# A change to a kernel

A Trainium2 kernel in Tile for eight cores. Each change is traced through the code before it is run; then its result is given, and at the end why.

## The inputs

From the reference program:

~~~python
D_MODEL = 1024
BATCH = 1
SEQ = 1024
DEPTH = 2
N_A_LAYERS = DEPTH // 2
N_B_LAYERS = DEPTH - N_A_LAYERS
RET_HEADS = 4
RET_QK_DIM = 256
RET_V_DIM = 512
RET_WIDTH = RET_HEADS * RET_V_DIM
RET_QK_WIDTH = RET_HEADS * RET_QK_DIM
RET_CHUNK = 128
ROPE_BASE = 10000.0
SB_HEADS = 8
SB_QK_DIM = 128
SB_V_DIM = 256
SB_QK_WIDTH = SB_HEADS * SB_QK_DIM
SB_WIDTH = SB_HEADS * SB_V_DIM
SB_BLOCK = 128
EPS = 1e-6
kernel_name = "yoco_retention_stickbreaking_hybrid"
_drawn_inputs = setup_float32
def setup_float32(seed: int = 0) -> dict:
    key = jax.random.key(0)
    ks = jax.random.split(key, 12)
    d = D_MODEL
    ret_in_cols = 2 * RET_QK_WIDTH + 2 * RET_WIDTH
    sb_in_cols = SB_QK_WIDTH + SB_WIDTH
    kv_cols = SB_QK_WIDTH + SB_WIDTH
    def gain(k, shape):
        return 1.0 + 0.02 * jax.random.normal(k, shape, jnp.float32)
    def dense(k, shape, fan_in):
        return jax.random.normal(k, shape, jnp.float32) * (fan_in ** -0.5)
    return {
        "x": jax.random.normal(ks[0], (BATCH, SEQ, d), jnp.float32),
        "ret_norm_pre": gain(ks[1], (N_A_LAYERS, d)),
        "ret_w_in": dense(ks[2], (N_A_LAYERS, d, ret_in_cols), d),
        "ret_w_out": dense(ks[3], (N_A_LAYERS, RET_WIDTH, d), RET_WIDTH),
        "ret_norm_post": gain(ks[4], (N_A_LAYERS, d)),
        "kv_norm": gain(ks[5], (d,)),
        "w_kv": dense(ks[6], (d, kv_cols), d),
        "sb_norm_pre": gain(ks[7], (N_B_LAYERS, d)),
        "sb_w_in": dense(ks[8], (N_B_LAYERS, d, sb_in_cols), d),
        "sb_w_out": dense(ks[9], (N_B_LAYERS, SB_WIDTH, d), SB_WIDTH),
        "sb_norm_post": gain(ks[10], (N_B_LAYERS, d)),
    }
def setup_float32(seed=0):
    import zlib
    import numpy as np
    out = dict(_drawn_inputs(seed))
    spreads = {}
    factors = {'ret_norm_post': 3.309, 'kv_norm': 4.223, 'sb_norm_pre': 4.375, 'sb_norm_post': 5.052}
    for name, (base, spread) in spreads.items():
        noise = np.random.default_rng([zlib.crc32(name.encode()), seed]).standard_normal(out[name].shape)
        drawn = base * np.exp(spread * noise) if base else spread * noise
        out[name] = __import__('jax').numpy.asarray(drawn.astype(out[name].dtype))
    for name, factor in factors.items():
        out[name] = (out[name] * factor).astype(out[name].dtype)
    return out
def setup_inputs():
    return {k: jnp.asarray(v).astype(jnp.bfloat16) for k, v in setup_float32(0).items()}
~~~

## The kernel

This version passes the check below. Lines that stand in the diff are not repeated here, as marked.

~~~python
import math
import numpy as np
import concourse.bass as bass
from concourse import mybir
from concourse.libnrt import (
    TRN2_NUM_CORES_PER_NODE,
    PhysicalAddress,
    get_dma_mask_from_physical,
    logical_to_physical_core_id,
)
from concourse.kernels.custom_comms.operand import DstId, remote_transfer
AF = mybir.ActivationFunctionType
ALU = mybir.AluOpType
BF = mybir.dt.bfloat16
F32 = mybir.dt.float32
F16 = mybir.dt.float16
ET = mybir.EngineType
GROUPS = [list(range(8))]
EPS = 1e-6
def _h(a):
    return np.ascontiguousarray(a).astype(np.float16)
def input_shard_spec():
    return {}
def p2p(arm, sem, moves):
    c = arm.logical % 8
    me = arm.pa.phys
    todo = []
    for n, (d, src, dst) in enumerate(moves(c)):
        to = logical_to_physical_core_id(arm.logical - c + d, arm.node_id_4, trn_type="TRN2")
        todo.append((bin(get_dma_mask_from_physical(me, to)).count("1"), n, to, src, dst))
    each = 16 // len(todo)
    if sum(t[0] < 16 for t in todo) * each > 8:
        each //= 2
    taken, out = 0, []
    for _, _, to, src, dst in sorted(todo, key=lambda t: t[:2]):
        free = get_dma_mask_from_physical(me, to) & ~taken
        mask = sum(1 << e for e in [e for e in range(16) if free >> e & 1][:each])
        taken |= mask
        pa = PhysicalAddress.from_phys(to)
        out.append(remote_transfer(dst_ids=[DstId(rid=pa.rid, pnc=pa.pnc)], dma_engine_mask=mask, remote_sem=sem, src=src, dst=dst))
    return out
def kernel(tc, ins, outs):
    nc = tc.nc
    x_d = ins["x"][0]
    w_in = ins["ret_w_in"][0].rearrange("(k p) n -> p k n", p=128)
    w_out = ins["ret_w_out"][0].rearrange("(k p) n -> p k n", p=128)
    w_kv = ins["w_kv"].rearrange("(k p) n -> p k n", p=128)
    s_in = ins["sb_w_in"][0].rearrange("(k p) n -> p k n", p=128)
    inv = (1.0 / (10000.0 ** (np.arange(128, dtype=np.float32) / 128.0))).astype(np.float32)
    eye = np.eye(128, dtype=np.float32)
    jj, ii = np.meshgrid(np.arange(128), np.arange(128), indexing="ij")
# ... lines 52 to 58 stand in the diff
        pos = (128 * (2 * np.arange(4)[:, None] + par) + np.arange(128)[None, :]).reshape(-1)
        ang = inv[:, None] * pos[None, :].astype(np.float32)
        tab[c, :, 0] = 0.25 * np.cos(ang)
        tab[c, :, 1] = 0.25 * np.sin(ang)
        lg = np.log1p(-(2.0 ** (-5.0 - hd)))
        for n, shift in enumerate((0, 128 * (2 * par - 1))):
            dd = (256 * np.arange(4)[:, None] + shift + np.arange(128)[None, :]).reshape(1, -1) - np.arange(128)[:, None]
            tab[c, :, 2 + n] = np.where(dd >= 0, np.exp(lg * np.maximum(dd, 0)), 0.0)
    tab_d = nc.inline_tensor(_h(tab), name="c_tab")
    pid = nc.sync.partition_id()
    par = (pid >> 1) & 1
    hd = ((pid >> 2) & 1) * 2 + (pid & 1)
    with (
        tc.sbuf_pool(name="cst", bufs=1) as cp,
        tc.sbuf_pool(name="big", bufs=12) as bigp,
        tc.sbuf_pool(name="wk", bufs=1) as wp,
        tc.sbuf_pool(name="rot", bufs=2) as rp,
        tc.sbuf_pool(name="sm", bufs=4) as sp,
        tc.psum_pool(name="mm", bufs=5) as mmp,
        tc.psum_pool(name="tp", bufs=3) as tpp,
        tc.manual_schedule(engines={ET.PE, ET.DVE, ET.Activation, ET.Pool, ET.SP}),
    ):
        def mm_tile():
# ... lines 82 to 90 stand in the diff
        xT = bigp.tile([128, 8, 512], F16, name="xT", tag="big")
        for b in range(4):
            nc.sync.dma_start(out=x_sb[:, b, :], in_=x_d[bass.ds(par * 128 + 256 * b, 128), :])
        nc.sync.dma_start(out=gr[1][:], in_=ins["kv_norm"].rearrange("(a p) -> a p", p=128))
        nc.sync.dma_start(out=gr[2][:], in_=ins["sb_norm_pre"][0].rearrange("(a p) -> a p", p=128))
        wqk = bigp.tile([128, 2, 8, 256], BF, name="wqk", tag="big")
        nc.sync.dma_start(out=wqk[:, 1], in_=w_in[:, :, bass.ds(hd * 256 + 1024, 256)])
        tab = wp.tile([128, 4, 512], F16, name="tab")
        nc.sync.dma_start(out=tab[:], in_=tab_d[bass.ds(pid, 1)][0])
        wv = bigp.tile([128, 8, 512], BF, name="wv", tag="big")
        nc.sync.dma_start(out=wv[:], in_=w_in[:, :, bass.ds(hd * 512 + 2048, 512)])
# ... lines 102 to 113 stand in the diff
        nc.vector.memset(mhalf[:], -0.5)
        zeros = cp.tile([128, 1], F32, name="zeros")
# ... lines 116 to 125 stand in the diff
        for _ in range(5):
            nc.tensor.matmul(wps[:], lhsT=wrm[:, 0:128], rhs=wrm[:], start=True, stop=True)
        identb = cp.tile([128, 128], BF, name="identb")
        nc.vector.tensor_copy(identb[:], ident)
        id32 = cp.tile([8, 8], F32, name="id32")
        nc.vector.tensor_copy(id32[:], cst[0:8, 0:8])
        gT = cp.tile([128, 24], F32, name="gT")
        def gain(n):
            grh = cp.tile([8, 128], F32, name=f"grh{n}")
            nc.vector.tensor_copy(grh[:], gr[n][:])
            gps = mm_tile()
            nc.tensor.matmul(gps[:, 0:8], lhsT=grh[:], rhs=id32[:], start=True, stop=True)
            nc.vector.tensor_copy(gT[:, 8 * n:8 * n + 8], gps[:, 0:8])
        ssq = cp.tile([128, 4], F32, name="ssq")
        rx = cp.tile([128, 4], F32, name="rx")
        gain(0)
        def x_square(b, eng):
            if eng == "act":
                junk = rp.tile([128, 1024], F16, name="junk")
                nc.scalar.activation(junk[:], x_sb[:, b, :], AF.Square, accum_out=ssq[:, b:b + 1])
            else:
                t2 = rp.tile([128, 1024], F16, name="junkd", tag="t2")
                nc.vector.tensor_tensor_reduce(out=t2[:], in0=x_sb[:, b, :], in1=x_sb[:, b, :], scale=1.0, scalar=0.0, op0=ALU.mult, op1=ALU.add, accum_out=ssq[:, b:b + 1])
        for b in range(4):
            s = slice(b * 128, (b + 1) * 128)
            tp = tp_tile(BF)
            for k in range(8):
                nc.tensor.transpose(tp[:, k, :], x_sb[:, b, k * 128:(k + 1) * 128], identb[:])
            nc.vector.tensor_tensor(xT[:, 0:5, s], tp[:, 0:5], gT[:, 0:5].unsqueeze(2).to_broadcast([128, 5, 128]), op=ALU.mult)
            for k in range(5, 8):
                nc.scalar.activation(xT[:, k, s], tp[:, k, :], AF.Copy, scale=gT[:, k:k + 1])
        for b in range(4):
            x_square(b, ("act", "dve")[b % 2])
        def proj(n):
            out = []
            for m in range(2):
                ps = mm_tile()
                for k in range(8):
                    nc.tensor.matmul(ps[:], lhsT=wqk[:, n, k, m * 128:(m + 1) * 128], rhs=xT[:, k, :], start=(k == 0), stop=(k == 7))
                out.append(ps)
            return out
        def rope(dst, ps):
            parts = []
            for m in range(2):
                for f in range(2):
                    a = rp.tile([128, 512], F16, name=f"r{m}{f}")
                    nc.vector.tensor_tensor(a[:], ps[m][:], csr[:, f, :], op=ALU.mult)
                    parts.append(a)
            nc.vector.tensor_tensor(dst[:, 0, :], parts[0][:], parts[3][:], op=ALU.subtract)
            nc.vector.tensor_tensor(dst[:, 1, :], parts[1][:], parts[2][:], op=ALU.add)
        for _ in range(2):
            nc.tensor.matmul(wps[:], lhsT=wrm[:, 0:128], rhs=wrm[:], start=True, stop=True)
        kps = proj(1)
        kT = [wp.tile([128, 2, 512], F16, name=f"kT{n}", tag=f"kT{n}") for n in range(2)]
        vS = [wp.tile([128, 4, 512], F16, name=f"vS{n}", tag=f"vS{n}") for n in range(2)]
        qT = wp.tile([128, 2, 512], F16, name="qT", tag="qT")
        def v_proj(b):
            ps = mm_tile()
            for k in range(8):
                nc.tensor.matmul(ps[:], lhsT=xT[:, k, b * 128:(b + 1) * 128], rhs=wv[:, k, :], start=(k == 0), stop=(k == 7))
            nc.scalar.activation(vS[0][:, b, :], ps[:], AF.Copy, scale=rx[:, b:b + 1])
        rsqrt(rx[:], ssq[:], 4, 1.0 / 1024)
        diag = wp.tile([128, 4, 128], F32, name="diag", tag="ysA")
        nc.vector.tensor_tensor(diag[:], ident.unsqueeze(1).to_broadcast([128, 4, 128]), rx[:].unsqueeze(2).to_broadcast([128, 4, 128]), op=ALU.mult)
        v_proj(0)
        rps = mm_tile()
        nc.tensor.matmul(rps[:], lhsT=ones[:], rhs=diag[:].rearrange("p a b -> p (a b)"), start=True, stop=True)
        csr = wp.tile([128, 2, 512], F32, name="csr", tag="csr")
        for m in range(2):
            nc.vector.tensor_tensor(csr[:, m, :], rps[:], tab[:, m, :], op=ALU.mult)
        rope(kT[0], kps)
        for b in range(1, 4):
            v_proj(b)
        gain(1)
        gain(2)
        with tc.collective(replica_groups=GROUPS, shared_outs=[kT[1][:], vS[1][:]], sems=3) as cc:
            passed = cc.remote_sem_update_broadcast(cc.sems[2]).ins
            for n, t in enumerate((kT, vS)):
                for arm in tc.SwitchCoreId([ET.Pool], n=TRN2_NUM_CORES_PER_NODE):
                    cc.remote_dma_fused(p2p(arm, cc.sems[n].sem, lambda c: [(c ^ 2, t[0][:], t[1][:])]))
            for n, t in enumerate((kT, vS)):
                cc.wait_inc(cc.sems[n], 16, acquire=[t[1][:]])
            cc.wait_inc(cc.sems[2], passed.remote_sem_inc(), acquire=[kT[1][:]])
        wkv = bigp.tile([128, 8, 512], BF, name="wkv", tag="big")
        nc.gpsimd.memset(wkv[0:1, 0, 0:1], 0.0)
        nc.sync.dma_start(out=wkv[:, :, 0:128], in_=s_in[:, :, bass.ds(pid * 128, 128)])
        nc.sync.dma_start(out=wkv[:, :, 128:256], in_=w_kv[:, :, bass.ds(pid * 128, 128)])
# ... lines 213 to 230 stand in the diff
            for k in range(8):
                nc.tensor.matmul(ps[:], lhsT=xT[:, k, b * 128:(b + 1) * 128], rhs=wg[:, k, :], start=(k == 0), stop=(k == 7))
                if hook and k == 4:
                    hook()
            nc.scalar.activation(sg[:, b, :], ps[:], AF.Silu, scale=rx[:, b:b + 1])
        rope(qT, proj(0))
        wkv_h = wkv[:].bitcast(F16)
        wg2_h = wg2[:].bitcast(F16)
        gate_a(0)
        for k in range(8):
            nc.scalar.activation(wkv_h[:, k, 0:128], wkv[:, k, 0:128], AF.Copy, scale=gT[:, 16 + k:17 + k])
        ST = [[wp.tile([128, (4 - j) * 128], F16, name=f"ST{n}{j}") for j in range(4)] for n in range(2)]
        for j in range(4):
            for n in range(2):
                ps = mm_tile()
                W = (4 - j) * 128
                for m in range(2):
                    nc.tensor.matmul(ps[:, 0:W], lhsT=kT[n][:, m, j * 128:(j + 1) * 128], rhs=qT[:, m, j * 128:512], start=(m == 0), stop=(m == 1))
                nc.vector.tensor_tensor(ST[n][j][:], ps[:, 0:W], tab[:, 2 + n, 0:W], op=ALU.mult)
        ogs, ogTs, gn, mvs, rstd = {}, {}, {}, {}, {}
        def retain(b):
            ps = mm_tile()
            for j in range(b + 1):
                for n in range(2):
                    nc.tensor.matmul(ps[:], lhsT=ST[n][j][:, (b - j) * 128:(b - j + 1) * 128], rhs=vS[n][:, j, :], start=(j + n == 0), stop=(j == b and n == 1))
            gn[b] = ps
        def gn_stats(b):
            st = sp.tile([128, 6], F32, name="st")
            mvs[b] = sp.tile([128, 2], F32, name="mv")
            nc.vector.bn_stats(st[:], gn[b][:])
            nc.vector.bn_aggr(mvs[b][:], st[:])
        def gn_gate(b):
            mv = mvs[b]
            ogs[b] = rp.tile([128, 512], F16, name="og", tag="r01")
            nc.vector.scalar_tensor_tensor(ogs[b][:], gn[b][:], mv[:, 0:1], sg[:, b, :], op0=ALU.subtract, op1=ALU.mult)
            rstd[b] = sp.tile([128, 1], F32, name="rstd")
            rsqrt(rstd[b][:], mv[:, 1:2], 1, 1.0)
        ysn = [wp.tile([128, 2, 1024], F16, name=f"ysn{a}", tag=("ysA", "ysB")[a]) for a in range(2)]
        def og_transpose(b):
            tp = tp_tile()
            for k in range(4):
                nc.tensor.transpose(tp[:, k, :], ogs[b][:, k * 128:(k + 1) * 128], ident)
            ogTs[b] = rp.tile([128, 4, 128], F16, name="ogT", tag="r10")
            nc.scalar.copy(ogTs[b][:], tp[:, 0:4, :])
        def out_a(b, c):
            ps = mm_tile()
            for k in range(4):
                nc.tensor.matmul(ps[:], lhsT=ogTs[b][:, k, :], rhs=wo[:, k, c * 512:(c + 1) * 512], start=(k == 0), stop=(k == 3))
            o = ysn[b // 2][:, b % 2, c * 512:(c + 1) * 512]
            if c or b > 1:
# ... lines 281 to 348 stand in the diff
            return inc
        def wait_u(cc, sems, a, inc):
            for g in range(2):
                cc.wait_inc(sems[g], inc, acquire=[uA[a][:, 4 * g:4 * g + 4]])
        retain(0)
        gn_stats(0)
        gn_gate(0)
        retain(1)
        gn_stats(1)
        gate_a(1, lambda: og_transpose(0))
        gn_gate(1)
        out_a(0, 0)
        og_transpose(1)
# ... lines 362 to 376 stand in the diff
        for k in range(8):
            nc.vector.tensor_scalar(wg2_h[:, k, :], wg2[:, k, :], gT[:, 16 + k:17 + k], None, op0=ALU.mult)
# ... lines 379 to 411 stand in the diff
        v2 = wp.tile([128, 8, 256], F16, name="v2", tag="vS0")
        def proj_b(a, parts):
            s = slice(a * 512, (a + 1) * 512)
            ps = {n: mm_tile() for n in parts}
            for k in range(8):
                for n in parts:
                    w = wkv_h[:, k, n * 128:(n + 1) * 128] if n < 2 else wg2_h[:, k, (n - 2) * 128:(n - 1) * 128]
                    nc.tensor.matmul(ps[n][:], lhsT=w, rhs=uA[a][:, k, :], start=(k == 0), stop=(k == 7))
            return ps
        def qk_b(a, ps):
            s = slice(a * 512, (a + 1) * 512)
            nc.scalar.copy(q2[:, s], ps[0][:])
            nc.scalar.copy(k2[:, s], ps[1][:])
        def gate_b(a, ps):
            s = slice(a * 512, (a + 1) * 512)
            for e in range(2):
                sig = rp.tile([128, 512], F16, name="sig", tag="r10")
                nc.scalar.activation(sig[:], ps[2 + e][:], AF.Sigmoid)
                nc.vector.tensor_tensor(sgT[:, e, s], ps[2 + e][:], sig[:], op=ALU.mult)
        def v2_proj(t):
            ps = mm_tile()
            for u in range(2):
                for k in range(8):
                    nc.tensor.matmul(ps[:, u * 256:(u + 1) * 256], lhsT=uA[t // 4][:, k, (t + u) % 4 * 128:((t + u) % 4 + 1) * 128], rhs=wkv_h[:, k, 256:512], start=(k == 0), stop=(k == 7))
            nc.scalar.copy(v2[:, t:t + 2, :], ps[:].rearrange("p (u f) -> p u f", u=2))
        scl = -1.0 / math.sqrt(128.0)
        nP, wS, oS, ysrc, wTs = {}, {}, {}, {}, {}
        ybr = [bigp.tile([128, 4, 1024], F16, name=f"ybr{a}", tag="big") for a in range(2)]
        def sb_scores(i):
            W = (i + 1) * 128
            if i in (7, 6, 5, 4, 3):
                nP[i] = bigp.tile([128, 2, 1024], F32, name="nP", tag="big")[:]
            elif i == 2:
                low = bigp.tile([128, 2, 1024], F32, name="nP", tag="big")
                nP[2], nP[1], nP[0] = low[:, :, 0:384], low[:, :, 384:640], low[:, :, 640:768]
            for lo in reversed(range(0, W, 512)):
                hi = min(lo + 512, W)
                ps = mm_tile()
                nc.tensor.matmul(ps[:, 0:hi - lo], lhsT=q2[:, i * 128:(i + 1) * 128], rhs=k2[:, lo:hi], start=True, stop=(hi != W))
                if hi == W:
                    nc.tensor.matmul(ps[:, hi - lo - 128:hi - lo], lhsT=ident, rhs=smask, start=False, stop=True)
                nc.scalar.activation(nP[i][:, 0, lo:hi], ps[:, 0:hi - lo], AF.Sigmoid, scale=scl)
        def sb_weights(i, cut=0):
            W = (i + 1) * 128
            n, P = nP[i][:, 0], nP[i][:, 1]
            rev = slice(W - 1, None, -1)
            nc.vector.tensor_tensor_scan(P[:, rev], data0=n[:, rev], data1=zeros[:].to_broadcast([128, W]), initial=1.0, op0=ALU.mult, op1=ALU.add)
            if i < 4:
                w = wp.tile([128, W], F16, name=f"w{i}", tag=f"ST0{3 - i}")
            else:
                w = rp.tile([128, 1024], F16, name="w", tag="w")
            wS[i] = w
            nc.vector.memset(w[:, W - 1:W], 0.0)
            nc.vector.tensor_tensor(w[:, cut:W - 1], P[:, cut + 1:W], P[:, cut:W - 1], op=ALU.subtract)
            if cut:
                nc.gpsimd.tensor_tensor(w[:, 0:cut], P[:, 1:cut + 1], P[:, 0:cut], op=ALU.subtract)
        def sb_transpose(i):
            w = wS[i]
            tp = tp_tile()
            for j in range(i, -1, -1):
                nc.tensor.transpose(tp[:, j, :], w[:, j * 128:(j + 1) * 128], ident)
            wTs[i] = rp.tile([128, 8, 128], F16, name="wT", tag="wT")
            nc.scalar.copy(wTs[i][:, 0:i + 1, :], tp[:, 0:i + 1, :])
        def sb_out(i):
            ps = mm_tile()
            for e in range(2):
                for j in range(i + 1):
                    nc.tensor.matmul(ps[:, e * 128:(e + 1) * 128], lhsT=v2[:, j, e * 128:(e + 1) * 128], rhs=wTs[i][:, j, :], start=(j == 0), stop=(j == i))
            oS[i] = rp.tile([128, 2, 128], F16, name="ogt")
            nc.vector.tensor_tensor(oS[i][:], ps[:, 0:256].rearrange("p (e t) -> p e t", e=2), sgT[:, :, i * 128:(i + 1) * 128], op=ALU.mult)
        def sb_y(i):
            if i in (3, 1, 7, 5):
                ysrc[i // 2] = wp.tile([128, 2, 1024], F16, name="ysrc", tag=("ysA", "ysB")[i // 2 % 2])
            ys = ysrc[i // 2]
            for c in range(2):
                ps = mm_tile()
                for e in range(2):
# ... lines 489 to 557 stand in the diff
            sb_weights(1)
            sb_transpose(2)
            sb_weights(0)
            qk = proj_b(1, (0, 1))
            sb_out(3)
            sb_out(2)
            qk_b(1, qk)
            sb_transpose(1)
            sb_transpose(0)
            sb_y(3)
            inc = send_block(3)
            sb_scores(7)
            sb_out(1)
            sb_y(2)
            send_block(2)
            sb_out(0)
            sb_y(1)
            send_block(1)
            ps = proj_b(1, (2, 3))
            sb_weights(7)
            h_rows(1)
            sb_y(0)
            send_block(0)
            send_residual(cc, cc.sems[11])
            sb_scores(6)
            gate_b(1, ps)
            sb_weights(6)
            v2_proj(4)
# ... lines 586 to 592 stand in the diff
            sb_weights(5)
            sb_transpose(6)
            sb_out(7)
            sb_weights(4)
            sb_out(6)
            sb_y(7)
            send_block(7)
            sb_transpose(5)
            sb_y(6)
            send_block(6)
            sb_out(5)
            sb_transpose(4)
            sb_y(5)
            send_block(5)
            sb_out(4)
            ps = sum_rows((7, 6))
# ... lines 609 to 612 stand in the diff
~~~

## The check

Each version is built for the chip and then run in the instruction-level simulator with its race detector on. The run must end, and the outputs must be finite and agree with the reference within bounds. A version can fail by a data race, a semaphore race, a deadlock, NaN or inf, wrong values, a read of memory that it has not written, or a refusal by the build. The simulator fills memory that was never written with NaN and refuses most reads of bytes that still belong to an earlier tile. Tile gives a tile its slot at its first write; tiles of one tag take their slots in the order in which the code first writes them, while other ready work may be reordered; a deadlock over slots is found when the kernel is built. The race detector takes semaphore waits and drains, with what follows from them, as order. Queue order serves between TensorE's matmuls and transposes, except in the row-tile case below; on another engine it does not order a compute instruction's write after an earlier compute instruction's read, whatever the distance. It also counts as data races, when nothing orders them, two engines on one PSUM bank and 32-partition quadrant, reads included; two matmuls from different row tiles of one tiling mode into one bank and quadrant; and two Pool instructions in which different Q7 cores both read or both write the same 16 partitions, the cores being counted from each operand's start partition. A wait on an engine's compute instruction covers its earlier compute instructions. Most reads of SBUF or PSUM bytes last written under another tensor's name are refused, padding included.

## Change 1, to the kernel above

~~~diff
--- before.py
+++ after.py
@@ -52,7 +52,9 @@
     sb_mask = np.where(ii >= jj, -60000.0, 0.0)
     pick = np.zeros((128, 240), np.float32)
     pick[np.arange(128), 112 + np.arange(128) % 16] = 1.0
-    cst_d = nc.inline_tensor(_h(np.concatenate([eye, sb_mask, pick], 1)), name="c_cst")
+    pick2 = np.zeros((128, 192), np.float32)
+    pick2[np.arange(128), 64 + np.arange(128) % 64] = 1.0
+    cst_d = nc.inline_tensor(_h(np.concatenate([eye, sb_mask, pick, pick2], 1)), name="c_cst")
     tab = np.zeros((8, 128, 4, 512), np.float32)
     for c in range(8):
         par, hd = c >> 1 & 1, 2 * (c >> 2) + (c & 1)
@@ -82,9 +84,9 @@
             return mmp.tile([128, 512], F32, name="mm")
         def tp_tile(dt=F16):
             return tpp.tile([128, 8, 128], dt, name="tp", tag="tp")
-        cst = cp.tile([128, 496], F16, name="cst")
+        cst = cp.tile([128, 688], F16, name="cst")
         nc.scalar.dma_start(out=cst[:], in_=cst_d[:, :])
-        ident, smask, pick = cst[:, 0:128], cst[:, 128:256], cst[:, 256:496]
+        ident, smask, pick, pick2 = cst[:, 0:128], cst[:, 128:256], cst[:, 256:496], cst[:, 496:688]
         gr = [cp.tile([8, 128], BF, name=f"gr{n}") for n in range(3)]
         nc.scalar.dma_start(out=gr[0][:], in_=ins["ret_norm_pre"][0].rearrange("(a p) -> a p", p=128))
         x_sb = bigp.tile([128, 4, 1024], BF, name="x_sb", tag="big")
@@ -102,12 +104,13 @@
         nc.sync.dma_start(out=wqk[:, 0], in_=w_in[:, :, bass.ds(hd * 256, 256)])
         wg = bigp.tile([128, 8, 512], BF, name="wg", tag="big")
         nc.sync.dma_start(out=wg[:], in_=w_in[:, :, bass.ds(hd * 512 + 4096, 512)])
-        x_own = wp.tile([128, 1024], BF, name="x_own")
+        x_own = wp.tile([128, 2, 512], BF, name="x_own")
         for a in range(2):
-            nc.sync.dma_start(out=x_own[64 * a:64 * a + 64, :], in_=x_d[bass.ds(pid * 64 + 512 * a, 64), :])
+            for cc in range(2):
+                nc.sync.dma_start(out=x_own[64 * cc:64 * cc + 64, a], in_=x_d[bass.ds(pid * 64 + 512 * a, 64), cc * 512:(cc + 1) * 512])
         wo = bigp.tile([128, 4, 1024], BF, name="wo", tag="big")
         nc.sync.dma_start(out=wo[:], in_=w_out[:, bass.ds(hd * 4, 4), :])
-        ress = [wp.tile([128, 4, 1024], BF, name=f"res{a}") for a in range(2)]
+        ress = [wp.tile([128, 8, 512], BF, name=f"res{a}") for a in range(2)]
         for a in range(2):
             nc.gpsimd.memset(ress[a][:], 0.0)
         mhalf = cp.tile([128, 8], F32, name="mhalf")
@@ -116,10 +119,17 @@
         nc.vector.memset(zeros[:], 0.0)
         ones = cp.tile([128, 128], F32, name="ones")
         nc.vector.memset(ones[:], 1.0)
-        def rsqrt(dst, ssq, n, scale, q=slice(0, 128)):
+        def rsqrt(dst, ssq, n, scale):
             tmp = sp.tile([128, 8], F32, name="rs_tmp")
-            nc.vector.tensor_scalar(tmp[q, 0:n], ssq, scale, EPS, op0=ALU.mult, op1=ALU.add)
-            nc.gpsimd.tensor_tensor(dst, tmp[q, 0:n], mhalf[q, 0:n], op=ALU.pow)
+            nc.vector.tensor_scalar(tmp[:, 0:n], ssq, scale, EPS, op0=ALU.mult, op1=ALU.add)
+            nc.gpsimd.tensor_tensor(dst, tmp[:, 0:n], mhalf[:, 0:n], op=ALU.pow)
+        g2 = cp.tile([128, 128], F32, name="g2")
+        for cc in range(2):
+            nc.gpsimd.tensor_copy(g2[:, 64 * cc:64 * cc + 64], pick2[:, 64:128])
+        def row_sums(st, n):
+            ps = mm_tile()
+            nc.tensor.matmul(ps[:, 0:n], lhsT=g2[:], rhs=st, start=True, stop=True)
+            return ps[:, 0:n]
         wrm = rp.tile([128, 512], BF, name="wrm", tag="r00")
         nc.vector.memset(wrm[:], 0.0)
         wps = mm_tile()
@@ -213,18 +223,22 @@
         nc.sync.dma_start(out=wkv[:, :, 256:512], in_=w_kv[:, :, bass.ds(pid * 256 + 1024, 256)])
         wg2 = wp.tile([128, 8, 256], BF, name="wg2")
         nc.sync.dma_start(out=wg2[:], in_=s_in[:, :, bass.ds(pid * 256 + 1024, 256)])
-        gpost = cp.tile([128, 1024], BF, name="gpost")
-        nc.sync.dma_start(out=gpost[:], in_=ins["ret_norm_post"][0:1, :].to_broadcast([128, 1024]))
+        gpost = cp.tile([128, 512], BF, name="gpost")
+        for cc in range(2):
+            nc.sync.dma_start(out=gpost[64 * cc:64 * cc + 64, :], in_=ins["ret_norm_post"][0:1, cc * 512:(cc + 1) * 512].to_broadcast([64, 512]))
         wo2 = wp.tile([128, 2, 1024], BF, name="wo2")
         nc.sync.dma_start(out=wo2[:], in_=ins["sb_w_out"][0][bass.ds(pid * 256, 256), :].rearrange("(k p) n -> p k n", p=128))
-        gpost2 = cp.tile([128, 1024], BF, name="gpost2")
-        nc.sync.dma_start(out=gpost2[:], in_=ins["sb_norm_post"][0:1, :].to_broadcast([128, 1024]))
-        own_ssq = cp.tile([128, 1], F32, name="own_ssq")
-        junk = rp.tile([128, 1024], F16, name="junk")
-        nc.scalar.activation(junk[:], x_own[:], AF.Square, accum_out=own_ssq[:])
-        own_r = cp.tile([128, 1], F32, name="own_r")
-        own_inv = cp.tile([128, 1], F32, name="own_inv")
-        xu = wp.tile([128, 1024], F16, name="xu")
+        gpost2 = cp.tile([128, 512], BF, name="gpost2")
+        for cc in range(2):
+            nc.sync.dma_start(out=gpost2[64 * cc:64 * cc + 64, :], in_=ins["sb_norm_post"][0:1, cc * 512:(cc + 1) * 512].to_broadcast([64, 512]))
+        own_sq = cp.tile([128, 2], F32, name="own_sq")
+        for a in range(2):
+            junk = rp.tile([128, 512], F16, name="junk5", tag="junk")
+            nc.scalar.activation(junk[:], x_own[:, a], AF.Square, accum_out=own_sq[:, a:a + 1])
+        own_ssq = cp.tile([128, 2], F32, name="own_ssq")
+        own_r = cp.tile([128, 2], F32, name="own_r")
+        own_inv = cp.tile([128, 2], F32, name="own_inv")
+        xu = wp.tile([128, 2, 512], F16, name="xu")
         sg = wp.tile([128, 4, 512], F16, name="sg", tag="sg")
         def gate_a(b, hook=None):
             ps = mm_tile()
@@ -281,68 +295,61 @@
                 nc.scalar.activation(o, ps[:], AF.Copy, scale=rstd[b][:])
             else:
                 nc.vector.tensor_scalar(o, ps[:], rstd[b][:], None, op0=ALU.mult)
-        yb = bigp.tile([128, 4, 1024], F16, name="yb", tag="big")
+        yb = bigp.tile([128, 2, 2, 1024], F16, name="yb", tag="big")
         uA = [bigp.tile([128, 8, 512], F16, name=f"uA{a}", tag="big") for a in range(2)]
-        yg = wp.tile([128, 1024], F16, name="yg", tag="yg")
-        h1 = wp.tile([128, 1024], F32, name="h1", tag="h1")
+        yg = wp.tile([128, 2, 512], F16, name="yg", tag="yg")
+        h1 = wp.tile([128, 2, 512], F32, name="h1", tag="h1")
         uTs = [wp.tile([128, 8, 64], F16, name=f"uT{a}") for a in range(2)]
-        st3 = cp.tile([128, 6], F32, name="st3")
-        sm = cp.tile([128, 3], F32, name="sm")
-        ry = cp.tile([128, 1], F32, name="ry")
-        hs = cp.tile([128, 2], F32, name="hs")
-        rh = cp.tile([128, 1], F32, name="rh")
-        dg = cp.tile([128, 2, 64], F16, name="dg")
         def send_rows(cc, sem, a):
             def moves(c):
                 h, pr = 2 * (c >> 2) + (c & 1), c >> 1 & 1
-                return [(4 * u + 2 * pr + s, ysn[a][64 * s:64 * s + 64, u], yb[64 * a:64 * a + 64, h]) for u in range(2) for s in range(2)]
+                at = 64 * (h & 1)
+                return [(4 * u + 2 * pr + s, ysn[a][64 * s:64 * s + 64, u], yb[at:at + 64, a, h >> 1]) for u in range(2) for s in range(2)]
             for arm in tc.SwitchCoreId([ET.Pool], n=TRN2_NUM_CORES_PER_NODE):
                 cc.remote_dma_fused(p2p(arm, sem.sem, moves))
-        ysm = {}
-        def h_sum(a, c):
-            q, s = slice(64 * a, 64 * a + 64), slice(c * 512, (c + 1) * 512)
-            t2 = rp.tile([128, 2, 512], F16, name="t2", tag="t2")
-            ysm[c] = y = rp.tile([128, 512], F16, name="ysm")
-            nc.vector.tensor_tensor(t2[q], yb[q, 0:2, s], yb[q, 2:4, s], op=ALU.add)
-            nc.vector.tensor_tensor(y[q], t2[q, 0], t2[q, 1], op=ALU.add)
-        def h_sums(a, c):
-            q, s = slice(64 * a, 64 * a + 64), slice(c * 512, (c + 1) * 512)
-            y = ysm[c]
-            junk = rp.tile([128, 1024], F16, name="junk")
-            nc.scalar.activation(junk[q, 0:512], y[q], AF.Square, accum_out=st3[q, c:c + 1])
-            nc.vector.tensor_tensor(yg[q, s], y[q], gpost[q, s], op=ALU.mult)
-            nc.scalar.activation(junk[q, 512:1024], yg[q, s], AF.Square, accum_out=st3[q, 4 + c:5 + c])
+        st3s, rys = {}, {}
+        def h_sum(a):
+            ps = mm_tile()
+            for cc in range(2):
+                for u in range(2):
+                    nc.tensor.matmul(ps[:], lhsT=pick2[:, 64 - 64 * cc:192 - 64 * cc], rhs=yb[:, a, u, cc * 512:(cc + 1) * 512], start=(cc + u == 0), stop=(cc + u == 2))
+            st3s[a] = st3 = cp.tile([128, 3], F32, name=f"st3{a}")
+            nc.vector.tensor_tensor(yg[:, a], ps[:], gpost[:], op=ALU.mult)
+            junk = rp.tile([128, 512], F16, name="junk5", tag="junk")
+            nc.scalar.activation(junk[:], ps[:], AF.Square, accum_out=st3[:, 0:1])
             j2 = rp.tile([128, 512], F16, name="j2", tag="r11")
-            nc.vector.tensor_tensor_reduce(out=j2[q], in0=yg[q, s], in1=x_own[q, s], scale=1.0, scalar=0.0, op0=ALU.mult, op1=ALU.add, accum_out=st3[q, 2 + c:3 + c])
-        def h_norm(a, hook1=None, hook2=None):
-            q = slice(64 * a, 64 * a + 64)
-            nc.vector.tensor_tensor(sm[q, 0:1], st3[q, 0:1], st3[q, 1:2], op=ALU.add)
-            rsqrt(ry[q], sm[q, 0:1], 1, 1.0 / 1024, q)
-            nc.vector.tensor_scalar(sm[q, 1:2], st3[q, 2:3], st3[q, 3:4], 2.0, op0=ALU.add, op1=ALU.mult)
-            nc.vector.tensor_tensor(sm[q, 2:3], st3[q, 4:5], st3[q, 5:6], op=ALU.add)
-            if hook1:
-                hook1()
-            nc.vector.tensor_scalar(hs[q, 0:1], sm[q, 2:3], ry[q], sm[q, 1:2], op0=ALU.mult, op1=ALU.add)
-            nc.vector.tensor_scalar(hs[q, 1:2], hs[q, 0:1], ry[q], own_ssq[q], op0=ALU.mult, op1=ALU.add)
-            rsqrt(rh[q], hs[q, 1:2], 1, 1.0 / 1024, q)
-            if hook2:
-                hook2()
-            nc.vector.tensor_scalar(dg[q, 0, :], cst[q, q], rh[q], own_inv[q], op0=ALU.mult, op1=ALU.mult)
-            nc.vector.tensor_scalar(dg[q, 1, :], cst[q, q], rh[q], ry[q], op0=ALU.mult, op1=ALU.mult)
-        def h_transpose(a):
-            q = slice(64 * a, 64 * a + 64)
-            ps = mm_tile()
-            for k in range(8):
+            nc.vector.tensor_tensor_reduce(out=j2[:], in0=yg[:, a], in1=x_own[:, a], scale=2.0, scalar=0.0, op0=ALU.mult, op1=ALU.add, accum_out=st3[:, 1:2])
+            junk = rp.tile([128, 512], F16, name="junk5", tag="junk")
+            nc.scalar.activation(junk[:], yg[:, a], AF.Square, accum_out=st3[:, 2:3])
+        def h_norm(a, hook=None):
+            ps = row_sums(st3s[a][:], 3)
+            rys[a] = ry = cp.tile([128, 1], F32, name=f"ry{a}")
+            rsqrt(ry[:], ps[:, 0:1], 1, 1.0 / 1024)
+            sm = sp.tile([128, 2], F32, name="sm")
+            nc.vector.tensor_copy(sm[:], ps[:, 1:3])
+            if hook:
+                hook()
+            hs = sp.tile([128, 2], F32, name="hs")
+            nc.vector.tensor_scalar(hs[:, 0:1], sm[:, 1:2], ry[:], sm[:, 0:1], op0=ALU.mult, op1=ALU.add)
+            nc.vector.tensor_scalar(hs[:, 1:2], hs[:, 0:1], ry[:], own_ssq[:, a:a + 1], op0=ALU.mult, op1=ALU.add)
+            rh = sp.tile([128, 1], F32, name="rh")
+            rsqrt(rh[:], hs[:, 1:2], 1, 1.0 / 1024)
+            return rh
+        def h_transpose(a, rh):
+            dg = rp.tile([128, 2, 128], F16, name="dg")
+            nc.vector.tensor_scalar(dg[:, 0, :], ident, rh[:], own_inv[:, a:a + 1], op0=ALU.mult, op1=ALU.mult)
+            nc.vector.tensor_scalar(dg[:, 1, :], ident, rh[:], rys[a][:], op0=ALU.mult, op1=ALU.mult)
+            ps = mm_tile()
+            for k in range(4):
                 b = slice(k * 128, (k + 1) * 128)
-                o = ps[:, k * 64:(k + 1) * 64]
-                nc.tensor.matmul(o, lhsT=xu[q, b], rhs=dg[q, 0, :], start=True, stop=False)
-                nc.tensor.matmul(o, lhsT=yg[q, b], rhs=dg[q, 1, :], start=False, stop=True)
+                nc.tensor.matmul(ps[:, b], lhsT=xu[:, a, b], rhs=dg[:, 0, :], start=True, stop=False)
+                nc.tensor.matmul(ps[:, b], lhsT=yg[:, a, b], rhs=dg[:, 1, :], start=False, stop=True)
+            halves = ps[:].rearrange("p (k c t) -> p c k t", k=4, c=2)
             for g in range(2):
                 ev = nc.scalar.copy if g else nc.vector.tensor_copy
-                ev(uTs[a][:, 4 * g:4 * g + 4, :], ps[:, 256 * g:256 * g + 256].rearrange("p (k t) -> p k t", k=4))
+                ev(uTs[a][:, 4 * g:4 * g + 4, :], halves[:, g])
         def h_rows(a):
-            q = slice(64 * a, 64 * a + 64)
-            nc.vector.scalar_tensor_tensor(h1[q], yg[q], ry[q], x_own[q], op0=ALU.mult, op1=ALU.add)
+            nc.vector.scalar_tensor_tensor(h1[:, a], yg[:, a], rys[a][:], x_own[:, a], op0=ALU.mult, op1=ALU.add)
         def send_u(cc, sems, a):
             for g in range(2):
                 inc = cc.remote_dma_broadcast_einops(uA[a][:, 4 * g:4 * g + 4].rearrange("p k (r t) -> p k r t", r=8), uTs[a][:, 4 * g:4 * g + 4], remote_sem=sems[g], repeat="R P k t -> S P k R t")
@@ -362,15 +369,16 @@
         out_a(0, 1)
         out_a(1, 0)
         out_a(1, 1)
-        rsqrt(own_r[:], own_ssq[:], 1, 1.0 / 1024)
+        nc.vector.tensor_copy(own_ssq[:], row_sums(own_sq[:], 2))
+        rsqrt(own_r[:], own_ssq[:], 2, 1.0 / 1024)
         nc.vector.tensor_scalar(own_inv[:], own_ssq[:], 1.0 / 1024, EPS, op0=ALU.mult, op1=ALU.add)
         nc.vector.tensor_tensor(own_inv[:], own_inv[:], own_r[:], op=ALU.mult)
-        nc.vector.tensor_scalar(xu[:], x_own[:], own_r[:], None, op0=ALU.mult)
-        with tc.collective(replica_groups=GROUPS, shared_outs=[yb[0:64]], sems=2) as cc:
+        nc.vector.tensor_tensor(xu[:], x_own[:], own_r[:].unsqueeze(2).to_broadcast([128, 2, 512]), op=ALU.mult)
+        with tc.collective(replica_groups=GROUPS, shared_outs=[yb[:, 0]], sems=2) as cc:
             passed = cc.remote_sem_update_broadcast(cc.sems[1]).ins
             send_rows(cc, cc.sems[0], 0)
-            cc.wait_inc(cc.sems[0], 16, acquire=[yb[0:64]])
-            cc.wait_inc(cc.sems[1], passed.remote_sem_inc(), acquire=[yb[0:64]])
+            cc.wait_inc(cc.sems[0], 16, acquire=[yb[:, 0]])
+            cc.wait_inc(cc.sems[1], passed.remote_sem_inc(), acquire=[yb[:, 0]])
         def fold_kv(ks):
             for k in ks:
                 nc.scalar.activation(wkv_h[:, k, 128:512], wkv[:, k, 128:512], AF.Copy, scale=gT[:, 8 + k:9 + k])
@@ -379,33 +387,32 @@
         fold_kv(range(4))
         gate_a(2)
         retain(2)
-        gate_a(3)
-        h_sum(0, 0)
-        h_sums(0, 0)
         gn_stats(2)
         gn_gate(2)
+        gate_a(3)
+        h_sum(0)
         og_transpose(2)
         retain(3)
-        h_sum(0, 1)
-        h_sums(0, 1)
+        gn_stats(3)
+        gn_gate(3)
         out_a(2, 0)
-        h_norm(0, lambda: gn_stats(3), lambda: gn_gate(3))
+        rh = h_norm(0)
         out_a(2, 1)
-        fold_kv(range(4, 8))
         og_transpose(3)
-        h_transpose(0)
+        h_transpose(0, rh)
         out_a(3, 0)
         out_a(3, 1)
+        fold_kv(range(4, 8))
         h_rows(0)
         warm = sp.tile([128, 1], F32, name="warm")
         nc.scalar.activation(warm[:], zeros[:], AF.Sigmoid)
-        with tc.collective(replica_groups=GROUPS, shared_outs=[uA[0][:, 0:4], uA[0][:, 4:8], yb[64:128]], sems=4) as cc:
+        with tc.collective(replica_groups=GROUPS, shared_outs=[uA[0][:, 0:4], uA[0][:, 4:8], yb[:, 1]], sems=4) as cc:
             passed = cc.remote_sem_update_broadcast(cc.sems[3]).ins
             inc = send_u(cc, cc.sems[0:2], 0)
             send_rows(cc, cc.sems[2], 1)
             wait_u(cc, cc.sems[0:2], 0, inc)
-            cc.wait_inc(cc.sems[2], 16, acquire=[yb[64:128]])
-            cc.wait_inc(cc.sems[3], passed.remote_sem_inc(), acquire=[yb[64:128]])
+            cc.wait_inc(cc.sems[2], 16, acquire=[yb[:, 1]])
+            cc.wait_inc(cc.sems[3], passed.remote_sem_inc(), acquire=[yb[:, 1]])
         q2 = wp.tile([128, 1024], F16, name="q2", tag="kT0")
         k2 = wp.tile([128, 1024], F16, name="k2", tag="kT1")
         sgT = wp.tile([128, 2, 1024], F16, name="sgT", tag="sg")
@@ -489,69 +496,69 @@
                     nc.tensor.matmul(ps[:], lhsT=oS[i][:, e, :], rhs=wo2[:, e, c * 512:(c + 1) * 512], start=(e == 0), stop=(e == 1))
                 ev = nc.scalar.copy if c or i < 6 else nc.vector.tensor_copy
                 ev(ys[:, i % 2, c * 512:(c + 1) * 512], ps[:])
-        hf = wp.tile([128, 1024], BF, name="hf", tag="yg")
-        outv = outs[0][0].rearrange("(i q) d -> q i d", q=128)
-        y2 = wp.tile([128, 1024], F32, name="y2", tag="csr")
-        sq = cp.tile([128, 2], F32, name="sq")
-        r2 = cp.tile([128, 1], F32, name="r2")
+        hfs = wp.tile([128, 2, 512], BF, name="hfs", tag="yg")
+        outv = outs[0][0].rearrange("(a i c p) (h f) -> a h i p c f", a=2, i=4, p=16, h=2)
         def send_block(i):
             return cc.remote_dma_broadcast_einops(ybr[i // 4][:, i % 4], ysrc[i // 2][:, i % 2], remote_sem=cc.sems[i], rearrange="R (S p) f -> S (R p) f", sizes=dict(S=8, p=16))
-        def gather(sem, blocks):
+        def gather(sem, hf, res):
             for arm in tc.SwitchCoreId([ET.Pool], n=TRN2_NUM_CORES_PER_NODE):
                 if arm.logical % 8:
                     me = DstId(rid=arm.pa.rid, pnc=arm.pa.pnc)
                     for _ in range(6):
                         cc.remote_dma_fused([remote_transfer(dst_ids=[me], dma_engine_mask=0xFFFF, remote_sem=sem)])
-                cc.remote_dma_fused(p2p(arm, sem, lambda c: [(0, hf[16 * i:16 * i + 16, :], ress[i // 4][16 * c:16 * c + 16, i % 4]) for i in blocks]))
+                cc.remote_dma_fused(p2p(arm, sem, lambda c: [(0, hf[n], res[n][:, c]) for n in range(2)]))
         def sum_rows(blocks):
             for i in blocks:
                 cc.wait_inc(cc.sems[i], inc, acquire=[ybr[i // 4][:, i % 4]])
-            ps = [mm_tile() for _ in range(2)]
-            for n, i in enumerate(blocks):
-                for c in range(2):
-                    nc.tensor.matmul(ps[c][:], lhsT=pick[:, 112 - 16 * i:240 - 16 * i], rhs=ybr[i // 4][:, i % 4, c * 512:(c + 1) * 512], start=(n == 0), stop=(n == len(blocks) - 1))
+            ps = mm_tile()
+            todo = [(i, c) for i in blocks for c in range(2)]
+            for n, (i, c) in enumerate(todo):
+                at = 64 * c + 16 * (i % 4)
+                nc.tensor.matmul(ps[:], lhsT=pick[:, 112 - at:240 - at], rhs=ybr[i // 4][:, i % 4, c * 512:(c + 1) * 512], start=(n == 0), stop=(n == len(todo) - 1))
             return ps
-        def finish_rows(blocks, sem, ps=None):
-            b0, nb = min(blocks), len(blocks)
-            q = slice(16 * b0, 16 * (b0 + nb))
-            ps = ps or sum_rows(blocks)
+        def finish_rows(blocks, sem, ps):
+            a, b0, nb = blocks[0] // 4, min(blocks) % 4, len(blocks)
+            sq = sp.tile([128, 1], F32, name="sq")
+            junk = rp.tile([128, 512], F16, name="junk5", tag="junk")
+            nc.scalar.activation(junk[:], ps[:], AF.Square, accum_out=sq[:])
+            y2 = wp.tile([128, 512], F32, name="y2", tag="csr")
+            nc.vector.tensor_tensor(y2[:], ps[:], gpost2[:], op=ALU.mult)
+            r2 = sp.tile([128, 1], F32, name="r2")
+            rsqrt(r2[:], row_sums(sq[:], 1), 1, 1.0 / 1024)
+            hf = hfs[:, sem % 2]
+            nc.vector.scalar_tensor_tensor(hf, y2[:], r2[:], h1s[:, a], op0=ALU.mult, op1=ALU.add)
+            rows = [slice(64 * c + 16 * b0, 64 * c + 16 * (b0 + nb)) for c in range(2)]
+            res = [ress[a][q] for q in rows]
+            gather(cc.sems[sem].sem, [hfs[q, sem % 2] for q in rows], res)
+            cc.wait_inc(cc.sems[sem], 96, acquire=res)
             for c in range(2):
-                s = slice(c * 512, (c + 1) * 512)
-                junk = rp.tile([128, 1024], F16, name="junk")
-                nc.scalar.activation(junk[q, 0:512], ps[c][q, :], AF.Square, accum_out=sq[q, c:c + 1])
-                nc.vector.tensor_tensor(y2[q, s], ps[c][q, :], gpost2[q, s], op=ALU.mult)
-            nc.vector.tensor_tensor(sq[q, 0:1], sq[q, 0:1], sq[q, 1:2], op=ALU.add)
-            rsqrt(r2[q, :], sq[q, 0:1], 1, 1.0 / 1024, q)
-            nc.vector.scalar_tensor_tensor(hf[q, :], y2[q, :], r2[q, :], h1s[q, :], op0=ALU.mult, op1=ALU.add)
-            res = ress[b0 // 4][:, b0 % 4:b0 % 4 + nb]
-            gather(cc.sems[sem].sem, sorted(blocks))
-            cc.wait_inc(cc.sems[sem], 96, acquire=[res])
-            nc.sync.dma_start(out=outv[:, b0:b0 + nb], in_=res)
+                eng = (nc.sync, nc.scalar)[c]
+                for i in range(nb):
+                    at = 64 * c + 16 * (b0 + i)
+                    eng.dma_start(out=outv[a, c, b0 + i], in_=ress[a][at:at + 16])
         qk_b(0, proj_b(0, (0, 1)))
-        ps = proj_b(0, (2, 3))
-        for c in range(2):
-            h_sum(1, c)
-            h_sums(1, c)
-        h_norm(1)
+        h_sum(1)
         v2_proj(0)
-        h_transpose(1)
         for i in (3, 2, 1, 0):
             sb_scores(i)
+        rh = h_norm(1)
         v2_proj(2)
-        h1s = wp.tile([128, 1024], F32, name="h1s", tag="vS1")
+        h_transpose(1, rh)
+        ps = proj_b(0, (2, 3))
+        sb_weights(3)
+        h1s = wp.tile([128, 2, 512], F32, name="h1s", tag="vS1")
         with tc.collective(replica_groups=GROUPS, shared_outs=[uA[1][:, 0:4], uA[1][:, 4:8]], sems=2) as cc:
             wait_u(cc, cc.sems[0:2], 1, send_u(cc, cc.sems[0:2], 1))
         def send_residual(cc, sem):
             for a in range(2):
                 def moves(c):
-                    i = 4 * a + c // 2
-                    return [(4 * (c % 2) + n, h1[64 * a + 16 * n:64 * a + 16 * n + 16, :], h1s[16 * i:16 * i + 16, :]) for n in range(4)]
+                    i = 16 * (c // 2)
+                    return [(4 * (c % 2) + n, h1[at + 16 * n:at + 16 * n + 16, a], h1s[at + i:at + i + 16, a]) for n in range(4) for at in (0, 64)]
                 for arm in tc.SwitchCoreId([ET.Pool], n=TRN2_NUM_CORES_PER_NODE):
                     cc.remote_dma_fused(p2p(arm, sem.sem, moves))
-        outs_l = [ybr[i // 4][:, i % 4] for i in range(8)] + [ress[0][:], ress[1][:, 2:4], ress[1][:, 0:2], h1s[:]]
+        outs_l = [ybr[i // 4][:, i % 4] for i in range(8)] + [ress[0][:], ress[1][:], h1s[:]]
         with tc.collective(replica_groups=GROUPS, shared_outs=outs_l, sems=13) as cc:
             passed = cc.remote_sem_update_broadcast(cc.sems[12]).ins
-            sb_weights(3)
             gate_b(0, ps)
             sb_weights(2)
             sb_transpose(3)
@@ -586,7 +593,7 @@
             sb_scores(5)
             cc.wait_inc(cc.sems[11], 24, acquire=[h1s[:]])
             cc.wait_inc(cc.sems[12], passed.remote_sem_inc(), acquire=[h1s[:]])
-            finish_rows((3, 2, 1, 0), 8)
+            finish_rows((3, 2, 1, 0), 8, sum_rows((3, 2, 1, 0)))
             v2_proj(6)
             sb_transpose(7)
             sb_scores(4)
@@ -609,4 +616,4 @@
             sb_y(4)
             send_block(4)
             finish_rows((7, 6), 9, ps)
-            finish_rows((5, 4), 10)
+            finish_rows((5, 4), 10, sum_rows((5, 4)))
~~~

### Trace

1. The diff, hunk by hunk.
 - `pick2` joins `cst`, now 688 columns.
 - `x_own` becomes `[128, 2, 512]`, column half on the partition's upper bit; `ress` becomes `[128, 8, 512]`.
 - `rsqrt` loses `q`; `g2` and `row_sums` are new (one `mm` tile for each call of `row_sums`).
 - `gpost`, `gpost2` shrink to 512 columns; `own_*` get two columns.
 - `yb` becomes `[128, 2, 2, 1024]`; `h_sum` sums in PSUM; `h_norm`, `h_transpose`, `h_rows` use all 128 partitions.
 - The first two `yb` collectives share `yb[:, 0]` and `yb[:, 1]`; `gn_stats(3)` and `fold_kv` move.
 - `hfs` (tag `yg`), `gather`, `sum_rows`, `finish_rows` are rewritten; output DMAs use SP and ACT.
 - `h1s` and `send_residual` change to 8 moves; `sb_weights(3)` moves before a collective; `sb_scores` moves before `h_norm(1)`.

2. Selectors. 128+128+240+192 = 688 matches the tile. `pick2[p, 64+p%64] = 1`. In `h_sum`, cc=0 takes columns 64:192, so m = p%64; cc=1 takes 0:128, so m = 64+p%64. Half cc therefore lands on partitions 64cc+t, summed over p and p+64. `g2[:, 64cc+m]` is 1 where p%64 = m, so `row_sums` gives each partition the sum of its two halves. Both Pool copies start at partition 0, so each Q7 core keeps its own 16 partitions. `g2` and the statistics are both F32.

3. Does `stop=(cc + u == 2)` fire once? The sums are 0, 1, 1, 2: start on the first, stop on the last only. One accumulation group in one bank.

4. `yb` coverage. Destination 4u+2pr+s receives from the four heads of parity pr, at `64 * (h & 1)` and slot `h >> 1`. Heads 0 to 3 give (0,0), (64,0), (0,1), (64,1): all 128 partitions and both slots. The destinations are unchanged, so each target's engine count is unchanged and the wait for 16 stands. `yb[:, 0]` and `yb[:, 1]` are disjoint bytes, each acquired before its `h_sum`.

5. `h_sum` reads `ps` on DVE and ACT. The Trainium skill says two engines on one bank and quadrant collide, reads included. Both are in the same tile, and Tile serializes same-bank pairs of engines, so the reads are ordered. Each instruction has one PSUM tensor input.

6. Arithmetic of the norm. `st3` columns are Σy², 2Σyg·x, Σyg². `hs0 = Σyg²·ry + 2Σyg·x`; `hs1 = hs0·ry + own_ssq`: the norm of x + ry·yg. The old factor 2.0 is now in `scale=2.0`. `own_sq` columns are written by ACT for a=0,1 before `row_sums(own_sq[:], 2)`. The `rsqrt` width 2 fits `mhalf[128, 8]`.

7. `h_transpose`. Out partition is the feature within block k, column 64c+t, so the true feature block is 4c+k. `"p (k c t) -> p c k t"` gives `halves[:, g]` of `[128, 4, 64]` into `uTs[a][:, 4g:4g+4]`. Right. Each k closes its group before the next `start=True`, so cleared bits hurt no open group.

8. Residual. Token = 512a+64c+t; block 4a+c//2; row in block 64(c%2)+t; owner 4(c%2)+n. The destination row `at + 16*(c//2)` agrees with `sum_rows`' `at = 64*c + 16*(i%4)`. Over c//2 = 0..3 and both halves all 128 rows of each a arrive, under the name `h1s`.

9. Does the unchanged wait of 24 on `sems[11]` still hold with 8 moves? The old constants must be resolved first. If a transfer adds its mask's popcount, old `gather` gives 16 from an unrestricted sender and 8 from a restricted one (4·4 > 8 halves `each`). 96 over eight senders means four of each kind. Old residual: per a, four senders, two with `each` 4 and two with 2: 12, twice 24. That agrees. New: 8 moves, `each` = 2 unrestricted; restricted 8·2 = 16 > 8 gives 1. Two moves per target: 4 or 2 as before. Per a 2·4+2·2 = 12; total 24. The two moves per target are adjacent in n, so the greedy choice takes the same engines one part at a time and does not run out.

10. `gather`: two moves, `each` 8, or 4 where restricted: 16 or 8 per sender, 96 at core 0. Other cores add 6·16 = 96 to themselves. `hfs[q, sem % 2]` and `res[n][:, c]` are both `[64, 512]` (or `[32, 512]`).

11. `sum_rows`: the slice starts at 112−at ≥ 0 (at ≤ 112), ends at 240−at ≤ 240. Todo has 8 entries for four blocks, 4 for two; start and stop are at the ends. For (7, 6) the rows of blocks 4 and 5 are zero from the selector; `r2` becomes about 1000, times 0, plus `h1s`: finite, and not sent.

12. Is `hfs[:, 0]`, read by sem 8's DMA, overwritten early for sem 10? Before, rows were disjoint; now all 128 are rewritten. On a core other than 0 the 96 comes from its own dummies and does not cover the p2p read. The order must come from Tile's write-after-read tracking of the remote DMA's source. Nothing sits in `tile_critical`, and the source is passed as an access pattern to `remote_dma_fused`. The same mechanism must already carry the slot of `ysn`, sent by `send_rows` and refilled by `ysrc`. Closed with a remainder of doubt.

13. `acquire=res` now names two partition slices of a shared output; formerly each acquire equalled one listed entry. The slices lie inside `ress[0][:]` and `ress[1][:]`. Sem 9 covers rows 64c+32..64c+63, sem 10 rows 64c..64c+31: disjoint, so core 0's output reads never meet sem 10's writes. Whether the builder demands an exact match is not printed; the remaining risk is there.

14. Output. `outv[a, c, b0+i]` is `[16, 8, 512]` with rows 512a+128i+16c+p; `ress[a][at:at+16]` is `[16, 8, 512]` with sender on the middle axis. Right. ACT's DMA waits for sem 8; every core's gather 8 needs only sends placed earlier, so there is no cycle.

15. Slots. `hfs` takes `yg`'s slot at its first write, after `h_rows(1)`, the last reader. `y2` (tag `csr`) is read before the next is written. `big` keeps its order: `nP[3]`, `low`, then `uA[1]`. `mm` has five slots: around `h_norm(0)` and `h_norm(1)` each tile's consumer is issued without needing a later PE tile; `proj_b(0, (2, 3))` holds two until `gate_b(0, ps)`, with no `mm` tile between. Space falls: `gpost`s lose 2048 bytes, `ysm` 2048; `g2`, `cst`, `dg` add under 2 KiB.

16. Moved reads. `fold_kv(range(4, 8))` still precedes `proj_b` and `v2_proj`. `sb_weights(3)` follows `sb_scores(3)`, and its `w` slot (`ST00`) was last read by `retain(3)`. The name `cc` as a loop variable is rebound by each `with`, and the loops in `h_sum` are local, so `send_block` sees the collective.

17. Weighing: layouts, counts and slots agree throughout. The riskiest new access is the rewrite of `hfs[:, 0]` under sem 10, closed by Tile's tracking of the source in `cc.remote_dma_fused(p2p(arm, sem, ...hf[n]...))`; next is the partial acquire. The forecast is that the version passes.

Verdict before the run: it passes the check (chance of passing: 80 in 100).

### Result

The version passed the check.

## Why change 1 passed

A near version failed with a data race:

~~~text
concourse.bass_interp.WorkerRaceCondition: Worker process crashed during simulation: 1 (exit code 1), 2 (exit code 1), 3 (exit code 1), 4 (exit code 1), 5 (exit code 1), 6 (exit code 1), 7 (exit code 1), 8 (exit code 1)
[cut]
~~~

From that version to this one:

~~~diff
--- before.py
+++ after.py
@@ -337,16 +337,16 @@
             return rh
         def h_transpose(a, rh):
-            dg = rp.tile([128, 2, 64], F16, name="dg")
-            nc.vector.tensor_scalar(dg[:, 0, :], pick2[:, 64:128], rh[:], own_inv[:, a:a + 1], op0=ALU.mult, op1=ALU.mult)
-            nc.vector.tensor_scalar(dg[:, 1, :], pick2[:, 64:128], rh[:], rys[a][:], op0=ALU.mult, op1=ALU.mult)
-            ps = mm_tile()
-            for k in range(8):
-                q, b = slice(64 * (k // 4), 64 * (k // 4) + 64), slice(k % 4 * 128, k % 4 * 128 + 128)
-                o = ps[:, k * 64:(k + 1) * 64]
-                nc.tensor.matmul(o, lhsT=xu[q, a, b], rhs=dg[q, 0, :], start=True, stop=False)
-                nc.tensor.matmul(o, lhsT=yg[q, a, b], rhs=dg[q, 1, :], start=False, stop=True)
+            dg = rp.tile([128, 2, 128], F16, name="dg")
+            nc.vector.tensor_scalar(dg[:, 0, :], ident, rh[:], own_inv[:, a:a + 1], op0=ALU.mult, op1=ALU.mult)
+            nc.vector.tensor_scalar(dg[:, 1, :], ident, rh[:], rys[a][:], op0=ALU.mult, op1=ALU.mult)
+            ps = mm_tile()
+            for k in range(4):
+                b = slice(k * 128, (k + 1) * 128)
+                nc.tensor.matmul(ps[:, b], lhsT=xu[:, a, b], rhs=dg[:, 0, :], start=True, stop=False)
+                nc.tensor.matmul(ps[:, b], lhsT=yg[:, a, b], rhs=dg[:, 1, :], start=False, stop=True)
+            halves = ps[:].rearrange("p (k c t) -> p c k t", k=4, c=2)
             for g in range(2):
                 ev = nc.scalar.copy if g else nc.vector.tensor_copy
-                ev(uTs[a][:, 4 * g:4 * g + 4, :], ps[:, 256 * g:256 * g + 256].rearrange("p (k t) -> p k t", k=4))
+                ev(uTs[a][:, 4 * g:4 * g + 4, :], halves[:, g])
         def h_rows(a):
             nc.vector.scalar_tensor_tensor(h1[:, a], yg[:, a], rys[a][:], x_own[:, a], op0=ALU.mult, op1=ALU.add)
~~~

The most easily broken place is `h_transpose`. The new layout keeps the two column halves of `xu` and `yg` on partitions 0–63 and 64–127, and eight feature blocks must land in one `mm` tile, which is one PSUM bank.

The near version took each half alone: `q` is `slice(64 * (k // 4), 64 * (k // 4) + 64)`. For k = 0..3 the operands start at partition 0, for k = 4..7 at 64. These are two 64-row tiles of the array. All sixteen matmuls write 128 partitions of one `ps`, each k in its own columns, without a wait between them.

The deciding rule is in the check's text and in the Trainium skill on PSUM: different row tiles of one tiling mode may not write one bank and quadrant together, and queue order does not serve there. Disjoint columns do not help. The message reports a race but names no pair; the likely pair is a k < 4 matmul against a k ≥ 4 matmul.

The passing lines `lhsT=xu[:, a, b], rhs=dg[:, 0, :]` contract all 128 partitions against a diagonal built from `ident`, so only one row tile exists, and `halves` separates the two halves at evacuation. The kernel before the change also used 64-row operands, but its `q` was fixed by `a`, so each `ps` had one row tile.

On a chip. No chip run of this version is shown, and a pass in the simulator leaves that open.

The trace in hindsight. Step 7 touches the decisive place, but checks only layout and accumulation bits; it never asks which array rows the matmuls use, so the full 128-partition operands that keep the bank safe go unnamed. Step 17 ranks `hfs` and the partial acquire as riskiest instead. The pass settles for the simulator the doubts left in steps 12 and 13: the rewrite of `hfs[:, 0]` raised no race, and `acquire=res` with partition slices was accepted. Step 9's counts recompute to 24, and step 10's to 96, but the mix of restricted and unrestricted senders was inferred from the old constants. The engine masks are not printed; the residual's total does not depend on them, because the two adjacent moves to a target take together the engines that its one move took before.

To carry over. When a relayout puts a matmul's contraction halves on different partition ranges, check that all matmuls into one PSUM bank and quadrant use the same row tile, or that a wait or an explicit drain orders them; disjoint columns and queue order do not protect two row tiles of one tiling mode.
